# A change to a kernel

A Trainium2 kernel in Tile for eight cores. Each change is traced through the code before it is run; then its result is given, and at the end why.

## The inputs

From the reference program:

~~~python
D_MODEL = 1024
BATCH = 1
SEQ = 256
DEPTH = 2
HEAD_DIM = 64
A_HEADS = 4
MOBA_BLOCK = 256
MOBA_TOPK = 3
MOBA_Q_CHUNK = 128
B_HEADS = 8
B_KV_HEADS = 2
WINDOW = 128
C_HEADS = 4
SB_Q_BLOCK = 128
MEM_LEN = 256
X_HEADS = 4
X_HEAD_DIM = 128
D_FF = 2816
N_EXPERTS = 8
TOP_K = 2
D_FF_EXPERT = 3584
ROPE_THETA = 10000.0
EPS = 1e-6
N_BRANCH = 3
A_W = A_HEADS * HEAD_DIM
B_QW = B_HEADS * HEAD_DIM
B_KVW = B_KV_HEADS * HEAD_DIM
C_W = C_HEADS * HEAD_DIM
X_W = X_HEADS * X_HEAD_DIM
IN_W = 3 * A_W + B_QW + 2 * B_KVW + 3 * C_W + N_BRANCH * D_MODEL
N_DENSE = (DEPTH + 1) // 2
N_MOE = DEPTH // 2
kernel_name = "hybrid_moba_swa_stickbreak_gated_moe"
F32 = jnp.float32
_drawn_inputs = setup_float32
def setup_float32(seed: int = 0) -> dict:
    key = jax.random.key(0)
    ks = jax.random.split(key, 24)
    def w(k, shape, fan_in):
        return jax.random.normal(k, shape, F32) * (fan_in ** -0.5)
    def gain(k, shape):
        return 1.0 + 0.02 * jax.random.normal(k, shape, F32)
    return {
        "x": jax.random.normal(ks[0], (BATCH, SEQ, D_MODEL), F32),
        "mem": jax.random.normal(ks[1], (BATCH, MEM_LEN, D_MODEL), F32),
        "norm_mix": gain(ks[2], (DEPTH, D_MODEL)),
        "w_in": w(ks[3], (DEPTH, D_MODEL, IN_W), D_MODEL),
        "w_proj_a": w(ks[4], (DEPTH, A_W, D_MODEL), A_W),
        "w_proj_b": w(ks[5], (DEPTH, B_QW, D_MODEL), B_QW),
        "w_proj_c": w(ks[6], (DEPTH, C_W, D_MODEL), C_W),
        "w_mix_out": w(ks[7], (DEPTH, D_MODEL, D_MODEL), D_MODEL),
        "sinks": 0.5 * jax.random.normal(ks[8], (DEPTH, B_HEADS), F32),
        "norm_cross": gain(ks[9], (DEPTH, D_MODEL)),
        "norm_mem": gain(ks[10], (DEPTH, D_MODEL)),
        "w_xq": w(ks[11], (DEPTH, D_MODEL, X_W), D_MODEL),
        "w_xkv": w(ks[12], (DEPTH, D_MODEL, 2 * X_W), D_MODEL),
        "w_xo": w(ks[13], (DEPTH, X_W, D_MODEL), X_W),
        "norm_ffn": gain(ks[14], (DEPTH, D_MODEL)),
        "ffn_gate": w(ks[15], (N_DENSE, D_MODEL, D_FF), D_MODEL),
        "ffn_up": w(ks[16], (N_DENSE, D_MODEL, D_FF), D_MODEL),
        "ffn_down": w(ks[17], (N_DENSE, D_FF, D_MODEL), D_FF),
        "moe_router": w(ks[18], (N_MOE, D_MODEL, N_EXPERTS), D_MODEL),
        "moe_gate": w(ks[19], (N_MOE, N_EXPERTS, D_MODEL, D_FF_EXPERT), D_MODEL),
        "moe_up": w(ks[20], (N_MOE, N_EXPERTS, D_MODEL, D_FF_EXPERT), D_MODEL),
        "moe_down": w(ks[21], (N_MOE, N_EXPERTS, D_FF_EXPERT, D_MODEL), D_FF_EXPERT),
        "final_norm": gain(ks[22], (D_MODEL,)),
    }
def setup_float32(seed=0):
    import zlib
    import numpy as np
    out = dict(_drawn_inputs(seed))
    spreads = {}
    factors = {'sinks': 4.112,
     'norm_cross': 4.447,
     'norm_mem': 2.782,
     'final_norm': 7.996,
     'norm_ffn': 2.719}
    for name, (base, spread) in spreads.items():
        noise = np.random.default_rng([zlib.crc32(name.encode()), seed]).standard_normal(out[name].shape)
        drawn = base * np.exp(spread * noise) if base else spread * noise
        out[name] = jnp.asarray(drawn.astype(out[name].dtype))
    for name, factor in factors.items():
        out[name] = (out[name] * factor).astype(out[name].dtype)
    return out
def setup_inputs():
    return {k: jnp.asarray(v).astype(jnp.bfloat16) for k, v in setup_float32(0).items()}
~~~

## The kernel

This version passes the check below. Parts that the changes do not touch are left out, as marked.

~~~python
import numpy as np
import concourse.bass as bass
from concourse import mybir
BF = mybir.dt.bfloat16
F32 = mybir.dt.float32
F16 = mybir.dt.float16
ACT = mybir.ActivationFunctionType
OP = mybir.AluOpType
AX = mybir.AxisListType
GROUPS = [list(range(8))]
EPS = 1e-6
NEG = -1e30
# ... lines 13 to 23 left out
def make_consts():
# ... lines 25 to 28 left out
    half = 32
    inv = 10000.0 ** (-np.arange(half, dtype=np.float32) / half)
# ... lines 31 to 37 left out
    rope = np.concatenate([ctab * qs, stab * qs], axis=1)
# ... lines 39 to 50 left out
    return ident, perm, rope, masks, mb
def kernel(tc, ins, outs):
    nc = tc.nc
    import ml_dtypes
    ident, perm, rope, masks, mb = make_consts()
    d_ip = nc.inline_tensor(np.concatenate([ident, perm], axis=1).astype(np.float16), name="c_ip")
    d_rope = nc.inline_tensor(rope, name="c_rope")
# ... lines 58 to 62 left out
    d_mb = nc.inline_tensor(mb.astype(ml_dtypes.bfloat16), name="c_mb")
    V, S, G, PE, SP = nc.vector, nc.scalar, nc.gpsimd, nc.tensor, nc.sync
    sp_pid = nc.sync.partition_id()
    sp_half = nc.sync.snap(sp_pid % 2)
    sp_h2 = nc.sync.snap(sp_pid // 2)
    sp_h4 = nc.sync.snap(sp_pid // 4)
    pe_half = nc.tensor.snap(nc.tensor.partition_id() % 2)
# ... lines 70 to 75 stand in the diff
        wp = es.enter_context(tc.sbuf_pool(name="wp", bufs=1))
        ap = es.enter_context(tc.sbuf_pool(name="ap", bufs=1))
        pp = es.enter_context(tc.psum_pool(name="pp", bufs=1))
        banks = list(range(8))
        turn = [0]
        def ps(name="ps", bank=None):
            if bank is None:
                bank = banks[turn[0] % len(banks)]
                turn[0] += 1
            return pp.tile([128, 512], F32, name=name, tag="b%d" % bank)
# ... lines 86 to 95 left out
        x_tok = ap.tile([32, 1024], BF, name="x_tok", tag="mm")
# ... lines 97 to 99 left out
        I16, PERM = ip[:, 0:128], ip[:, 128:256]
        A = nc.scalar
        grow = cp.tile([72, 128], BF, name="grow")
        for i, nm in enumerate(("norm_mix", "norm_cross", "norm_mem", "norm_ffn")):
            A.dma_start(out=grow[16 * i:16 * i + 16, :], in_=ins[nm].rearrange("l (k p) -> (l k) p", p=128))
        A.dma_start(out=grow[64:72, :], in_=ins["final_norm"].rearrange("(k p) -> k p", p=128))
        W = {}
        def alloc_layer(l):
            W["qkv", l] = wt_([128, 8, 9, 64], "wqkv%d" % l, 0)
            W["gate", l] = wt_([128, 8, 384], "wgate%d" % l, 9216)
            W["proj", l] = wt_([128, 8, 1024], "wproj%d" % l, 16384)
# ... lines 111 to 114 left out
        def q_qkv(l, order):
# ... lines 116 to 119 left out
            for j in order:
                job(lambda j=j: wdma(W["qkv", l][:, :, j, :], w[:, :, bass.ds(offs[j], 64)]))
        def q_gate(l):
            w = ins["w_in"][l].rearrange("(k p) n -> p k n", p=128)
            for h in range(4):
                job(lambda h=h: wdma(W["gate", l][:, 2 * h:2 * h + 2], w[:, 2 * h:2 * h + 2, bass.ds(2304 + sp_pid * 384, 384)]))
        def q_rows(key, l, src, k0, kn, step):
            v = src.rearrange("(k p) n -> p k n", p=128)
            for k in range(0, kn, step):
                job(lambda k=k: wdma(W[key, l][:, k0 + k:k0 + k + step], v[:, k:k + step, :]))
# ... lines 130 to 139 left out
        def q_xkv(l):
            src = ins["w_xkv"][l].rearrange("(k p) n -> p k n", p=128)
            for i in range(2):
                job(lambda i=i: wdma(W["xkv", l][:, :, i, :], src[:, :, bass.ds(512 * i + sp_h2 * 128, 128)]))
        alloc_layer(0)
        rp = cp.tile([128, 2, 256], F32, name="rp")
        mk = cp.tile([128, 512], BF, name="mk")
        mbt = [cp.tile([128, 386], BF, name="mb%d" % l) for l in range(2)]
        mem_tok = ap.tile([128, 2, 1024], BF, name="mem_tok", tag="rec")
        q_qkv(0, (2, 3, 0, 1, 4, 5, 6, 7, 8))
        A.dma_start(out=rp[:], in_=d_rope[:].rearrange("p (a n) -> p a n", a=2))
# ... lines 151 to 164 left out
        for i, nm in enumerate(("ffn_gate", "ffn_up")):
# ... lines 166 to 176 left out
        def q_moe(i):
            c, w = i // 3, i % 3
            cs = slice(c * 512, (c + 1) * 512)
            if w == 2:
                src = ins["moe_down"][0, 0, cs, :].rearrange("(k p) n -> p k n", p=128)
                for h in range(4):
                    job(lambda h=h: wdma(mw[i][:, h:h + 1], src[:, h:h + 1]))
            else:
                src = ins[("moe_gate", "moe_up")[w]][0, 0, :, cs].rearrange("(k p) n -> p k n", p=128)
# ... lines 186 to 193 left out
        islot = cp.tile([128, 2], F32, name="islot")
        G.iota(islot[:], pattern=[[128, 2]], base=0, channel_multiplier=1, allow_small_or_imprecise_dtypes=True)
        ones = cp.tile([128, 128], BF, name="ones")
        V.memset(ones[:], 1.0)
        ones32 = cp.tile([128, 128], F32, name="ones32")
        V.memset(ones32[:], 1.0)
# ... lines 200 to 203 left out
        obuf = cp.tile([128, 8, 2, 32], F16, name="obuf")
        G.memset(obuf[:], 0.0)
        cbuf = cp.tile([128, 8, 32], F16, name="cbuf")
        G.memset(cbuf[:], 0.0)
        pgn = ps("pgn")
        PE.matmul(pgn[:, 0:72], grow[:], I16[0:72, 0:72], start=True, stop=True)
        gn = cp.tile([128, 9, 8], F32, name="gn")
        V.tensor_copy(gn[:].rearrange("p a b -> p (a b)"), pgn[:, 0:72])
        gains = {nm: gn[:, 2 * i:2 * i + 2, :] for i, nm in enumerate(("norm_mix", "norm_cross", "norm_mem", "norm_ffn"))}
# ... lines 213 to 218 left out
        def exchange2(d1, s1, p1, d2, s2, p2):
            with tc.collective(replica_groups=GROUPS, shared_outs=[d1, d2], sems=2) as cc:
                r1, r2 = cc.sems
                i1 = cc.remote_dma_broadcast_einops(d1, s1, remote_sem=r1, **p1)
                i2 = cc.remote_dma_broadcast_einops(d2, s2, remote_sem=r2, **p2)
                cc.wait_inc(r1, i1, acquire=[d1])
                cc.wait_inc(r2, i2, acquire=[d2])
        GATHER = dict(repeat="R p f -> S p R f")
        A2A = dict(rearrange="R p S f -> S p R f")
        def allgather(dst, src):
            exchange(dst, src, repeat="R p f -> S p R f")
        def alltoall(dst, src):
            exchange(dst, src, rearrange="R p S f -> S p R f")
        def square(xt, tag):
            sq = ap.tile([128, 8, 32], BF, name="sq" + tag, tag="sq")
            S.activation(sq[:], xt, ACT.Square)
            return sq
        def rstd_from(sq, tag, mul=1.0):
            p = ps()
            for k in range(8):
                PE.matmul(p[0:32, 0:1], sq[:, k, :], ones[:, 0:1], start=(k == 0), stop=(k == 7))
            v = ap.tile([32, 1], F32, name="v" + tag, tag="v")
# ... lines 241 to 256 stand in the diff
            for m in range(2):
                i = V.tensor_copy(hp[:, :, m * 128:(m + 1) * 128].rearrange("p k (r t) -> p k r t", t=32),
                              h4[:, 4 * m:4 * m + 4].rearrange("p r k t -> p k r t"))
            return hp, i
        def transpose_in(tok, tag):
            p = ps()
            for k in range(8):
                PE.matmul(p[:, k * 32:(k + 1) * 32], tok[:, k * 128:(k + 1) * 128], I16[0:32, 0:32], start=True, stop=True)
            t = cp.tile([128, 8, 32], F32, name="xT" + tag, tag="xres", bufs=2)
            V.tensor_copy(t[:].rearrange("p k t -> p (k t)"), p[:, 0:256])
# ... lines 267 to 272 stand in the diff
        hall = ap.tile([128, 8, 8, 32], F16, name="hall", tag="hall")
        allgather(hall[:].rearrange("p r k t -> p r (k t)"), flat(h))
        mem = {}
        kv = {}
        def mem_prep():
            mT = cp.tile([128, 8, 256], BF, name="mT")
            for k2 in range(4):
                p = ps("pmT")
                for i in range(2):
                    for m in range(2):
                        PE.matmul(p[:, i * 256 + m * 128:i * 256 + (m + 1) * 128], mem_tok[:, m, (k2 * 2 + i) * 128:(k2 * 2 + i + 1) * 128], I16, start=True, stop=True)
                S.copy(mT[:, k2 * 2:k2 * 2 + 2, :].rearrange("p a b -> p (a b)"), p[:, 0:512])
            msq = ap.tile([128, 8, 256], BF, name="msq", tag="send")
            S.activation(msq[:], mT[:], ACT.Square)
            pms = ps("pms")
            for m in range(2):
                for k in range(8):
                    PE.matmul(pms[:, m:m + 1], msq[:, k, m * 128:(m + 1) * 128], ones[:, 0:1], start=(k == 0), stop=(k == 7))
            rv = ap.tile([128, 2], F32, name="rvm", tag="rvm")
            V.tensor_scalar(rv[:], pms[:, 0:2], 1.0 / 1024, EPS, OP.mult, OP.add)
            rmem = cp.tile([128, 258], F32, name="rmem")
            G.tensor_tensor(rmem[:, 256:258], rv[:], pw[:, 0:2], OP.pow)
            rdg = ap.tile([128, 2, 128], F32, name="rdg", tag="th")
            pmr = ps("pmr")
            for m in range(2):
                V.tensor_scalar(rdg[:, m, :], I16, rmem[:, 256 + m:257 + m], None, OP.mult)
                PE.matmul(pmr[:, m * 128:(m + 1) * 128], ones32[:], rdg[:, m, :], start=True, stop=True)
            V.tensor_copy(rmem[:, 0:256], pmr[:, 0:256])
            mem["T"], mem["r"] = mT, rmem
        def mem_split(l):
            mT = mem["T"]
            mhi = ap.tile([128, 8, 256], BF, name="mhi%d" % l, tag="mhi")
            mlo = ap.tile([128, 8, 256], BF, name="mlo%d" % l, tag="mlo")
            for k in range(8):
                g = gains["norm_mem"][:, l, k:k + 1]
                S.activation(mhi[:, k], mT[:, k], ACT.Copy, scale=g)
                V.scalar_tensor_tensor(mlo[:, k], mT[:, k], g, mhi[:, k], OP.mult, OP.subtract)
            mem["hi"], mem["lo"] = mhi, mlo
        def mem_mm(l):
            wkv = W["xkv", l]
            rmem = mem["r"]
            mhi, mlo = mem["hi"], mem["lo"]
            p = ps()
            for i, z in enumerate((mhi, mlo)):
# ... lines 317 to 319 left out
            V.tensor_tensor(kx[:], p[:, 0:256], rmem[:, 0:256], OP.mult)
            vx = cp.tile([128, 2, 128], F16, name="vx%d" % l)
            p2 = ps()
            for m in range(2):
                for i, z in enumerate((mhi, mlo)):
                    for k in range(8):
                        PE.matmul(p2[:, m * 128:(m + 1) * 128], z[:, k, m * 128:(m + 1) * 128], wkv[:, k, 1, :], start=(i == 0 and k == 0), stop=(i == 1 and k == 7))
                S.activation(vx[:, m, :], p2[:, m * 128:(m + 1) * 128], ACT.Copy, scale=rmem[:, 256 + m:257 + m])
            return kx, vx
        def split_gain(xt, g, tag):
            xg = ap.tile([128, 8, 32], F32, name="xs" + tag, tag="xg")
            V.tensor_tensor(xg[:], xt[:], g.unsqueeze(2).to_broadcast([128, 8, 32]), OP.mult)
            hi = ap.tile([128, 8, 32], BF, name="xhi" + tag, tag="xhi")
            S.copy(hi[:], xg[:])
            lo = ap.tile([128, 8, 32], BF, name="xlo" + tag, tag="xlo")
            V.tensor_tensor(lo[:], xg[:], hi[:], OP.subtract)
            return xg, hi, lo
        dm = cp.tile([128, 1], F32, name="dm")
        def dummy(f, src):
            S.activation(dm[0:src.shape[0]], src, f)
        def softmax_T(p, lo, hi, keytiles, tag, bank, scale=1.0):
            n = hi - lo
            nm = ap.tile([128, 1], F32, name="nm" + tag, tag="nm" + tag)
            V.tensor_reduce(nm[:], p[:, lo:hi], AX.X, OP.max, negate=True)
            e = ap.tile([128, n], F16, name="e" + tag, tag="e" + tag)
            sm = ap.tile([128, 1], F32, name="sm" + tag, tag="sm" + tag)
            S.activation(e[:], p[:, lo:hi], ACT.Exp, bias=nm[:], scale=1.0, accum_out=sm[:])
            rv = ap.tile([128, 1], F32, name="rv" + tag, tag="rv" + tag)
            V.reciprocal(rv[:], sm[:])
            dg = ap.tile([128, 128], F16, name="dg" + tag, tag="dg" + tag)
            V.tensor_scalar(dg[:], I16, rv[:], None, OP.mult)
            for i in range(keytiles):
                PE.matmul(bank[:, i * 128:(i + 1) * 128], e[:, i * 128:(i + 1) * 128], dg[:], start=True, stop=True)
        def mixer(l, hall, xt):
            wqkv, wgate = W["qkv", l], W["gate", l]
            def hT(k):
                return hall[:, :, k, :]
            def qk(j, name):
                p = ps(name)
# ... lines 359 to 455 stand in the diff
            for kt in range(2):
                i = V.tensor_tensor(ac[0:64, kt], o4[0:64, kt, 0], o4[0:64, kt, 1], OP.add)
                V.tensor_tensor(ac[64:128, kt], o4[0:64, kt, 2], o4[0:64, kt, 3], OP.add)
            o2 = orec[:].rearrange("p (kt r) j t -> p kt r j t", r=2)
            S.copy(bt[0:64], o2[64:128, :, 0, 0, :])
# ... lines 461 to 483 stand in the diff
                for k in range(8):
                    PE.matmul(pm[:, j * 32:(j + 1) * 32], wmix[:, k, j * 128:(j + 1) * 128], m16[:, k, :], start=(k == 0), stop=(k == 7))
            xn = cp.tile([128, 8, 32], F32, name="xm%d" % l, tag="xres", bufs=2)
            V.tensor_tensor(flat(xn), flat(xt), pm[:, 0:256], OP.add)
            return xn
        def cross(l, xt):
# ... lines 490 to 503 stand in the diff
            qr = ap.tile([128, 8, 32], F32, name="qr", tag="qr")
            alltoall(qr[:], qs[:].rearrange("p h r t -> p (h r) t"))
            if l == 0:
                kv[0] = mem_mm(0)
            kx, vx = kv[l]
            qx = ap.tile([128, 128], F32, name="qx", tag="qx")
            i = V.tensor_copy(qx[:].rearrange("p (r t) -> p r t", t=32), qr[:, bass.ds(v_half * 4, 4), :])
            hook("qr", l, i)
            L = ps("Lx")
            PE.matmul(L[:, 0:256], qx[:], kx[:], start=True, stop=True)
            t = ps("tx")
            softmax_T(L, 0, 256, 2, "x", t[:, 0:256])
# ... lines 516 to 519 left out
            po = ps("pox")
            for i in range(2):
                PE.matmul(po[:, 0:128], vx[:, i, :], pxT[:, i, :], start=(i == 0), stop=(i == 1))
            V.tensor_copy(cbuf[:, bass.ds(v_half * 4, 4), :], po[:, 0:128].rearrange("p (s t) -> p s t", t=32))
# ... lines 524 to 527 left out
            i = V.tensor_tensor(co[:], c2[:, :, 0, :], c2[:, :, 1, :], OP.add)
            hook("crec", l, i)
            wo = W["wo", l]
            pm = ps("pwo")
            for j in range(8):
                for k in range(4):
                    PE.matmul(pm[:, j * 32:(j + 1) * 32], wo[:, k, j * 128:(j + 1) * 128], co[:, k, :], start=(k == 0), stop=(k == 3))
            xn = cp.tile([128, 8, 32], F32, name="xc%d" % l, tag="xres", bufs=2)
            V.tensor_tensor(flat(xn), flat(xt), pm[:, 0:256], OP.add)
            return xn
        def reduce_add(send, xt, name):
# ... lines 539 to 544 stand in the diff
                PE.matmul(p[:, 0:256], I16, rec[:, r, :], start=(r == 0), stop=(r == 7))
            xn = cp.tile([128, 8, 32], F32, name=name, tag="xres", bufs=2)
            i = V.tensor_tensor(flat(xn), flat(xt), p[:, 0:256], OP.add)
            hook("rec", name, i)
            return xn
        def ffn(xt):
            hf = ap.tile([128, 8, 32], F16, name="hf", tag="h")
            norm(xt[:], gains["norm_ffn"][:, 0, :], hf[:], "f0")
            fa = ap.tile([128, 8, 8, 32], F16, name="fa", tag="hall")
            allgather(fa[:].rearrange("p r k t -> p r (k t)"), flat(hf))
            hid = ap.tile([128, 3, 256], F16, name="hid", tag="mm")
            for f in range(3):
                n = 128 if f < 2 else 96
                p = ps("pf")
                for u in range(2):
                    for k in range(8):
                        i = PE.matmul(p[0:n, u * 256:(u + 1) * 256], wfg[:, k, u, f * 128:f * 128 + n], fa[:, :, k, :], start=(k == 0), stop=(k == 7))
                        if f == u == k == 0:
                            hook("fa", 0, i)
                sl = ap.tile([128, 256], F32, name="sl", tag="tg", bufs=2)
# ... lines 565 to 571 stand in the diff
                for i in range(2):
                    j = jj * 2 + i
                    for f in range(3):
                        n = 128 if f < 2 else 96
                        PE.matmul(p[:, i * 256:(i + 1) * 256], wfd[0:n, f, j * 128:(j + 1) * 128], hid[0:n, f, :], start=(f == 0), stop=(f == 2))
                dst = send[:, :, jj * 2:jj * 2 + 2, :].rearrange("p s j t -> p j s t")
                src = p[:, 0:512].rearrange("p (j s t) -> p j s t", j=2, t=32)
                if jj % 2 == 0:
                    V.tensor_copy(dst, src)
                else:
                    S.copy(dst, src)
            return reduce_add(send, xt, "xf0")
        def moe(xt):
            pf = [ps("pf%d" % i, bank=i) for i in range(3)]
            for t in pf:
                V.memset(t[:], 0.0)
# ... lines 588 to 601 stand in the diff
            V.max(mx[:], lg[:])
            df = ap.tile([32, 1], F32, name="df", tag="df")
            V.tensor_scalar(df[:], mx[:, 0:1], mx[:, 1:2], rt2[:], OP.subtract, OP.mult)
            th = ap.tile([32, 1], F32, name="th2", tag="th2")
            S.activation(th[:], df[:], ACT.Tanh, scale=0.5)
            is1 = ap.tile([32, 8], F32, name="is1", tag="is1")
            V.tensor_scalar(is1[:], lg[:], mx[:, 0:1], -0.5, OP.is_ge, OP.add)
            V.tensor_scalar(is1[:], is1[:], th[:], 0.5, OP.mult, OP.add)
            wt = ap.tile([32, 8], F32, name="wt", tag="wt")
            V.scalar_tensor_tensor(wt[:], lg[:], mx[:, 1:2], is1[:], OP.is_ge, OP.mult)
            wrec = ap.tile([32, 8], F32, name="wrec", tag="wrec")
            dummy(ACT.Silu, th[:])
            exchange2(fa[:].rearrange("p r k t -> p r (k t)"), flat(hf), GATHER, wrec[:].unsqueeze(2), wt[:].unsqueeze(2), A2A)
            hp, i = repack(fa, "f1")
            hook("fam", 1, i)
            htok = ap.tile([128, 2, 1024], BF, name="htok", tag="mhi")
            for m in range(2):
                for q in range(2):
                    p = ps("ptk")
                    for k in range(4):
                        PE.matmul(p[:, k * 128:(k + 1) * 128], hp[:, 4 * q + k, m * 128:(m + 1) * 128], I16, start=True, stop=True)
                    dst = htok[:, m, q * 512:(q + 1) * 512]
                    if q:
                        S.copy(dst, p[:])
                    else:
                        V.tensor_copy(dst, p[:])
            acc = [ps("acc%d" % i, bank=4 + i) for i in range(4)]
            banks[:] = [3]
            sel = ap.tile([32, 8], F32, name="sel", tag="sel")
            V.tensor_scalar(sel[:], wrec[:], 0.0, None, OP.is_gt)
            cum = ap.tile([32, 8], F32, name="cum", tag="cum")
            V.tensor_tensor_scan(cum[:], sel[:], sel[:], 0.0, OP.add, OP.bypass)
            tot = ap.tile([32, 1], F16, name="tot", tag="tot")
            V.tensor_copy(tot[:], cum[:, 7:8])
            pc = ps("pc")
# ... lines 637 to 641 left out
            V.scalar_tensor_tensor(off[:], sel[:], -999.0, cum[:], OP.mult, OP.add)
            pos = ap.tile([32, 8], F16, name="pos", tag="pos")
            V.tensor_scalar(pos[:], off[:], pc[0:32, 0:1], 998.0, OP.add, OP.add)
            for r in range(4):
                PE.matmul(pc[:, 8:10], shift[:, 96 - 32 * r:224 - 32 * r], pos[:, r:r + 5:4], start=(r == 0), stop=(r == 3))
# ... lines 647 to 652 left out
            for m in range(2):
                V.tensor_scalar(P[:, m, :], iota[:], psl[:, m:m + 1], None, OP.is_equal)
            X = ap.tile([128, 8, 256], BF, name="X", tag="mlo")
            for q in range(4):
# ... lines 657 to 660 left out
                dst = X[:, 2 * q:2 * q + 2, :].rearrange("p a b -> p (a b)")
                if q % 2:
                    S.copy(dst, acc[q][:])
# ... lines 664 to 667 left out
            def spread(v, name):
                d = ap.tile([32, 8, 32], F16, name="d" + name, tag="dgw")
                V.tensor_tensor(d[:], I16[0:32, 0:32].unsqueeze(1).to_broadcast([32, 8, 32]), v[:].unsqueeze(2).to_broadcast([32, 8, 32]), OP.mult)
                p = ps("p" + name)
                PE.matmul(p[:, 0:256], ones16[0:32, :], d[:], start=True, stop=True)
                t = ap.tile([128, 256], F32, name=name, tag={"wb": "qs", "pb": "qr"}[name])
# ... lines 674 to 683 stand in the diff
                    hids[c] = ap.tile([128, 4, 256], BF, name="hidm", tag="hidm", bufs=2)
                p = pf[(4 * c + f) % 3]
                for ui in range(2):
                    for k in range(8):
                        PE.matmul(sh(p[:, ui * 256:(ui + 1) * 256]), mw[3 * c + ui][:, k, f * 128:(f + 1) * 128], sh(X[:, k, :]), start=(k == 0), stop=(k == 7))
                sl = ap.tile([128, 256], F32, name="sl", tag="tg", bufs=2)
                S.activation(sl[:], p[:, 0:256], ACT.Silu)
                V.tensor_tensor(hids[c][:, f, :], sl[:], p[:, 256:512], OP.mult)
            def down(c, f):
                for j in range(8):
                    PE.matmul(sh(acc[j // 2][:, (j % 2) * 256:(j % 2) * 256 + 256]), mw[3 * c + 2][:, f, j * 128:(j + 1) * 128], sh(hids[c][:, f, :]),
                              start=(c == 0 and f == 0 and j % 2 == 0), stop=(c == 6 and f == 3), skip_group_check=True)
            for F in range(30):
                if F < 28:
                    up(F // 4, F % 4)
                    if F % 4 == 3:
                        for i in (F // 4 * 3, F // 4 * 3 + 1):
# ... lines 701 to 706 stand in the diff
                        moe_alloc(F // 4 * 3 - 1 + 15)
                        q_moe(F // 4 * 3 - 1 + 15)
            y = ap.tile([128, 8, 256], F16, name="y", tag="hp")
            for q in range(4):
                dst = y[:, 2 * q:2 * q + 2, :].rearrange("p a b -> p (a b)")
                if q % 2:
                    S.copy(dst, acc[q][:])
                else:
                    V.tensor_copy(dst, acc[q][:])
            banks[:] = list(range(8))
            yt = ap.tile([128, 2, 1024], F16, name="yt", tag="mhi")
            for q in range(2):
                for m in range(2):
                    p = ps("pyt")
                    for k in range(4):
                        PE.matmul(p[:, k * 128:(k + 1) * 128], y[:, 4 * q + k, m * 128:(m + 1) * 128], I16, start=True, stop=True)
                    dst = yt[:, m, q * 512:(q + 1) * 512]
                    if m:
                        S.copy(dst, p[:])
# ... lines 726 to 728 left out
            for jj in range(4):
                p = ps("psc")
                for i in range(2):
                    j = 2 * jj + i
                    for m in range(2):
                        PE.matmul(p[:, i * 256:(i + 1) * 256], yt[:, m, j * 128:(j + 1) * 128], PT[:, m, :], start=(m == 0), stop=(m == 1))
                dst = send[:, :, jj * 2:jj * 2 + 2, :].rearrange("p s j t -> p j s t")
                src = p[:].rearrange("p (j s t) -> p j s t", j=2, t=32)
                if jj % 2:
                    S.copy(dst, src)
# ... lines 739 to 745 left out
        def hook(name, l, inst):
            pass
        moes(0, 1)
        xt = mixer(0, hall, x0)
# ... lines 750 to 763 left out
        hall1 = ap.tile([128, 8, 8, 32], F16, name="hall1", tag="hall")
        allgather(hall1[:].rearrange("p r k t -> p r (k t)"), flat(h1))
# ... lines 766 to 772 left out
        p = ps("pout")
        for k in range(8):
            j, i = k // 2, k % 2
            PE.matmul(p[32 * j:32 * j + 32, i * 128:(i + 1) * 128], yf[:, k, :], I16, start=True, stop=True, tile_position=(0, 32 * j))
# ... lines 777 to 782 left out
~~~

## The check

Each version is built for the chip and then run in the instruction-level simulator with its race detector on. The run must end, and the outputs must be finite and agree with the reference within bounds. A version can fail by a data race, a semaphore race, a deadlock, NaN or inf, wrong values, a read of memory that it has not written, or a refusal by the build. The simulator fills memory that was never written with NaN and refuses most reads of bytes that still belong to an earlier tile. Tile gives a tile its slot at its first write; tiles of one tag take their slots in the order in which the code first writes them, while other ready work may be reordered; a deadlock over slots is found when the kernel is built. The race detector takes semaphore waits and drains, with what follows from them, as order. Queue order serves between TensorE's matmuls and transposes, except in the row-tile case below; on another engine it does not order a compute instruction's write after an earlier compute instruction's read, whatever the distance. It also counts as data races, when nothing orders them, two engines on one PSUM bank and 32-partition quadrant, reads included; two matmuls from different row tiles of one tiling mode into one bank and quadrant; and two Pool instructions in which different Q7 cores both read or both write the same 16 partitions, the cores being counted from each operand's start partition. A wait on an engine's compute instruction covers its earlier compute instructions. Most reads of SBUF or PSUM bytes last written under another tensor's name are refused, padding included.

## Change 1, to the kernel above

~~~diff
--- before.py
+++ after.py
@@ -70,6 +70,7 @@
     v_pid = nc.vector.partition_id()
     v_half = nc.vector.snap(v_pid % 2)
     a_pid = nc.scalar.partition_id()
+    a_half = nc.scalar.snap(a_pid % 2)
     from contextlib import ExitStack
     with ExitStack() as es:
         cp = es.enter_context(tc.sbuf_pool(name="cp", bufs=1))
@@ -241,16 +242,18 @@
             V.tensor_scalar(v[:], p[0:32, 0:1], mul / 1024, mul * EPS, OP.mult, OP.add)
             r = ap.tile([32, 1], F32, name="r" + tag, tag="r")
             G.tensor_tensor(r[:], v[:], pw[0:32, 0:1], OP.pow)
-            dg = ap.tile([32, 32], F32, name="rd" + tag, tag="rd")
-            V.tensor_scalar(dg[:], I16[0:32, 0:32], r[:], None, OP.mult)
-            p2 = ps()
-            PE.matmul(p2[:, 0:32], ones32[0:32, :], dg[:], start=True, stop=True)
-            return r, p2[:, 0:32]
+            def finish():
+                dg = ap.tile([32, 32], F32, name="rd" + tag, tag="rd")
+                V.tensor_scalar(dg[:], I16[0:32, 0:32], r[:], None, OP.mult)
+                p2 = ps()
+                PE.matmul(p2[:, 0:32], ones32[0:32, :], dg[:], start=True, stop=True)
+                return p2[:, 0:32]
+            return r, finish
         def norm(xt, g, out, tag):
             sq = square(xt, tag)
             xg = ap.tile([128, 8, 32], F32, name="xg" + tag, tag="xg")
             V.tensor_tensor(xg[:], xt, g.unsqueeze(2).to_broadcast([128, 8, 32]), OP.mult)
-            _, r = rstd_from(sq, tag)
+            r = rstd_from(sq, tag)[1]()
             V.tensor_tensor(out, xg[:], r.unsqueeze(1).to_broadcast([128, 8, 32]), OP.mult)
         def repack(h4, tag):
             hp = ap.tile([128, 8, 256], F16, name="hp" + tag, tag="hp")
@@ -267,6 +270,7 @@
             return t
         def flat(t):
             return t[:].rearrange("p a b -> p (a b)")
+        es.enter_context(tc.manual_schedule(engines={mybir.EngineType.PE, mybir.EngineType.Activation, mybir.EngineType.DVE}))
         x0 = transpose_in(x_tok, "x")
         h = ap.tile([128, 8, 32], F16, name="h", tag="h")
         norm(x0[:], gains["norm_mix"][:, 0, :], h[:], "m0")
@@ -359,97 +363,133 @@
                 for k in range(8):
                     PE.matmul(p[:, 0:256], wqkv[:, k, j:j + 2, :], hT(k), start=(k == 0), stop=(k == 7))
                 return p
-            def rope_of(p, tag, qdst, kdst, half):
-                cs = ap.tile([128, 2, 256], F16, name="cs" + tag, tag="cs" + tag)
-                V.tensor_tensor(cs[:, 0, :], p[:, 0:256], rp[:, 0, :], OP.mult)
-                V.tensor_tensor(cs[:, 1, :], p[:, 0:256], rp[:, 1, :], OP.mult)
-                p2 = ps("rope" + tag)
-                PE.matmul(p2[:, 0:256], I16, cs[:, 0, :], start=True, stop=False)
-                PE.matmul(p2[:, 0:256], PERM, cs[:, 1, :], start=False, stop=True)
-                S.copy(kdst, p2[64:128, 0:256])
-                if half:
-                    V.tensor_copy(qdst, p2[0:64, bass.ds(v_half * 128, 128)])
-                else:
-                    V.tensor_copy(qdst, p2[0:64, 0:256])
             qA = ap.tile([64, 128], F16, name="qA", tag="qA")
             kA = ap.tile([64, 256], F16, name="kA", tag="kA")
             qB = ap.tile([64, 256], F16, name="qB", tag="qB")
             kB = ap.tile([64, 256], F16, name="kB", tag="kB")
             qC = ap.tile([64, 128], F16, name="qC", tag="qC")
             kC = ap.tile([64, 256], F16, name="kC", tag="kC")
-            pB = qk(2, "pB")
-            rope_of(pB, "B", qB[:], kB[:], False)
-            pA = qk(0, "pA")
-            rope_of(pA, "A", qA[:], kA[:], True)
-            pC = qk(4, "pC")
-            V.tensor_scalar(qC[:], pC[0:64, bass.ds(v_half * 128, 128)], 0.125, None, OP.mult)
-            S.copy(kC[:], pC[64:128, 0:256])
-            hp, ri = repack(hall, "m%d" % l)
-            hook("hall", l, ri)
-            pv = ps("pv")
-            for m in range(2):
-                for k in range(8):
-                    PE.matmul(pv[:, m * 192:(m + 1) * 192], hp[:, k, m * 128:(m + 1) * 128], wqkv[:, k, 6:9, :], start=(k == 0), stop=(k == 7))
             vv = ap.tile([128, 2, 192], F16, name="vv", tag="vv")
-            S.copy(vv[:].rearrange("p a b -> p (a b)"), pv[:, 0:384])
-            LB = ps("LB")
-            PE.matmul(LB[:, 0:386], I16, mbt[l][:], start=True, stop=False)
-            PE.matmul(LB[:, 0:128], qB[:, 0:128], kB[:, 0:128], start=False, stop=False)
-            PE.matmul(LB[:, 129:385], qB[:, 128:256], kB[:, 0:256], start=False, stop=True)
-            LA = ps("LA")
-            PE.matmul(LA[:, 0:256], I16, mk[:, 0:256], start=True, stop=False)
-            PE.matmul(LA[:, 0:256], qA[:], kA[:], start=False, stop=True)
-            LC = ps("LC")
-            PE.matmul(LC[:, 0:256], I16, mk[:, 256:512], start=True, stop=False)
-            PE.matmul(LC[:, 0:256], qC[:], kC[:], start=False, stop=True)
             gsend = ap.tile([128, 8, 3, 32], F16, name="gsend", tag="gsend")
-            def gate(j):
+            pT = ap.tile([128, 7, 128], F16, name="pT", tag="pT")
+            sc = ap.tile([128, 257], F32, name="sc", tag="sc")
+            tgs = {}
+            def gate_mm(j):
                 p = ps("pg")
                 for k in range(8):
                     PE.matmul(p[:, 0:256], wgate[:, k, j * 128:(j + 1) * 128], hT(k), start=(k == 0), stop=(k == 7))
-                tg = ap.tile([128, 256], F32, name="tg", tag="tg", bufs=2)
-                S.activation(tg[:], p[:, 0:256], ACT.Tanh, scale=0.5)
-                V.tensor_scalar(gsend[:, :, j, :], tg[:].rearrange("p (s t) -> p s t", t=32), 0.5, 0.5, OP.mult, OP.add)
-            pT = ap.tile([128, 7, 128], F16, name="pT", tag="pT")
-            t1 = ps("t1")
-            softmax_T(LB, 0, 129, 1, "b0", t1[:, 0:128])
-            softmax_T(LB, 129, 386, 2, "b1", t1[:, 128:384])
-            V.tensor_copy(pT[:, 0:3, :].rearrange("p a b -> p (a b)"), t1[:, 0:384])
-            gate(0)
-            t2 = ps("t2")
-            softmax_T(LA, 0, 256, 2, "a", t2[:, 0:256])
-            gate(1)
+                tgs[j] = p
+            def gate_act(j):
+                p = tgs[j]
+                tgs[j] = ap.tile([128, 256], F32, name="tg", tag="tg", bufs=2)
+                S.activation(tgs[j][:], p[:, 0:256], ACT.Tanh, scale=0.5)
+            def gate_out(j):
+                V.tensor_scalar(gsend[:, :, j, :], tgs[j][:].rearrange("p (s t) -> p s t", t=32), 0.5, 0.5, OP.mult, OP.add)
+            def rope_cs(p, tag):
+                cs = ap.tile([128, 2, 256], F16, name="cs" + tag, tag="cs" + tag)
+                V.tensor_tensor(cs[:, 0, :], p[:, 0:256], rp[:, 0, :], OP.mult)
+                V.tensor_tensor(cs[:, 1, :], p[:, 0:256], rp[:, 1, :], OP.mult)
+                return cs
+            def rope_mm(cs, tag):
+                p2 = ps("rope" + tag)
+                PE.matmul(p2[:, 0:256], I16, cs[:, 0, :], start=True, stop=False)
+                PE.matmul(p2[:, 0:256], PERM, cs[:, 1, :], start=False, stop=True)
+                return p2
+            LB, LA, LC = ps("LB"), ps("LA"), ps("LC")
+            PE.matmul(LB[:, 0:386], I16, mbt[l][:], start=True, stop=False)
+            PE.matmul(LA[:, 0:256], I16, mk[:, 0:256], start=True, stop=False)
+            PE.matmul(LC[:, 0:256], I16, mk[:, 256:512], start=True, stop=False)
+            V.memset(sc[:, 256:257], 1.0)
+            hp, _ = repack(hall, "m%d" % l)
+            pB = qk(2, "pB")
+            csB = rope_cs(pB, "B")
+            pC = qk(4, "pC")
+            S.copy(kC[:], pC[64:128, 0:256])
+            S.mul(qC[:], pC[0:64, bass.ds(a_half * 128, 128)], 0.125)
+            pA = qk(0, "pA")
+            csA = rope_cs(pA, "A")
+            PE.matmul(LC[:, 0:256], qC[:], kC[:], start=False, stop=True)
             th = ap.tile([128, 256], F32, name="th", tag="th")
             S.activation(th[:], LC[:, 0:256], ACT.Tanh, scale=0.5)
+            rB = rope_mm(csB, "B")
+            S.copy(kB[:], rB[64:128, 0:256])
+            S.copy(qB[:], rB[0:64, 0:256])
+            pv = ps("pv")
+            def v_mm(m):
+                for k in range(8):
+                    PE.matmul(pv[:, m * 192:(m + 1) * 192], hp[:, k, m * 128:(m + 1) * 128], wqkv[:, k, 6:9, :], start=(k == 0), stop=(k == 7))
+            v_mm(0)
             kp = ap.tile([128, 256], F32, name="kp", tag="kp")
             V.tensor_scalar(kp[:], th[:], -0.5, 0.5, OP.mult, OP.add)
-            sc = ap.tile([128, 257], F32, name="sc", tag="sc")
-            V.memset(sc[:, 256:257], 1.0)
+            rA = rope_mm(csA, "A")
+            S.copy(kA[:], rA[64:128, 0:256])
+            V.tensor_copy(qA[:], rA[0:64, bass.ds(v_half * 128, 128)])
+            PE.matmul(LB[:, 0:128], qB[:, 0:128], kB[:, 0:128], start=False, stop=False)
+            PE.matmul(LB[:, 129:385], qB[:, 128:256], kB[:, 0:256], start=False, stop=True)
+            parts = {"b0": (LB, 0, 129), "b1": (LB, 129, 386), "a": (LA, 0, 256)}
+            nm, e, sm, dg = {}, {}, {}, {}
+            def sm_max(t):
+                L, lo, hi = parts[t]
+                nm[t] = ap.tile([128, 1], F32, name="nm" + t, tag="nm" + t)
+                V.tensor_reduce(nm[t][:], L[:, lo:hi], AX.X, OP.max, negate=True)
+            def sm_exp(t):
+                L, lo, hi = parts[t]
+                e[t] = ap.tile([128, hi - lo], F16, name="e" + t, tag="e" + t)
+                sm[t] = ap.tile([128, 1], F32, name="sm" + t, tag="sm" + t)
+                S.activation(e[t][:], L[:, lo:hi], ACT.Exp, bias=nm[t][:], scale=1.0, accum_out=sm[t][:])
+            def sm_diag(t):
+                rv = ap.tile([128, 1], F32, name="rv" + t, tag="rv" + t)
+                V.reciprocal(rv[:], sm[t][:])
+                dg[t] = ap.tile([128, 128], F16, name="dg" + t, tag="dg" + t)
+                V.tensor_scalar(dg[t][:], I16, rv[:], None, OP.mult)
+            sm_max("b0")
+            sm_max("b1")
+            v_mm(1)
+            PE.matmul(LA[:, 0:256], qA[:], kA[:], start=False, stop=True)
+            sm_max("a")
+            sm_exp("b0")
+            sm_exp("b1")
             V.tensor_tensor_scan(sc[:, 255::-1], kp[:, ::-1], kp[:, ::-1], 1.0, OP.mult, OP.bypass)
+            sm_exp("a")
+            gate_mm(0)
+            S.copy(vv[:].rearrange("p a b -> p (a b)"), pv[:, 0:384])
+            gate_act(0)
+            sm_diag("b0")
+            sm_diag("b1")
             wC = ap.tile([128, 256], F16, name="wC", tag="wC")
             V.tensor_tensor(wC[:], sc[:, 1:257], sc[:, 0:256], OP.subtract)
+            sm_diag("a")
+            t1, t2 = ps("t1"), ps("t2")
+            PE.matmul(t1[:, 0:128], e["b0"][:, 0:128], dg["b0"][:], start=True, stop=True)
+            for i in range(2):
+                PE.matmul(t1[:, 128 + i * 128:256 + i * 128], e["b1"][:, i * 128:(i + 1) * 128], dg["b1"][:], start=True, stop=True)
             for i in range(2):
                 PE.matmul(t2[:, 256 + i * 128:384 + i * 128], wC[:, i * 128:(i + 1) * 128], I16, start=True, stop=True)
+            for i in range(2):
+                PE.matmul(t2[:, i * 128:(i + 1) * 128], e["a"][:, i * 128:(i + 1) * 128], dg["a"][:], start=True, stop=True)
+            V.tensor_copy(pT[:, 0:3, :].rearrange("p a b -> p (a b)"), t1[:, 0:384])
             S.copy(pT[:, 3:7, :].rearrange("p a b -> p (a b)"), t2[:, 0:512])
-            gate(2)
-            po = ps("po")
-            PE.matmul(po[64:128, 0:128], vv[:, 0, 64:128], pT[:, 0, :], start=True, stop=True)
+            gate_out(0)
+            gate_mm(1)
+            po, po2 = ps("po"), ps("po2")
+            PE.matmul(po2[64:128, 0:128], vv[:, 0, 64:128], pT[:, 0, :], start=True, stop=True)
             for i in range(2):
-                PE.matmul(po[64:128, 128:256], vv[:, i, 64:128], pT[:, 1 + i, :], start=(i == 0), stop=(i == 1))
+                PE.matmul(po2[64:128, 128:256], vv[:, i, 64:128], pT[:, 1 + i, :], start=(i == 0), stop=(i == 1))
             for i in range(2):
                 PE.matmul(po[0:64, 0:128], vv[:, i, 0:64], pT[:, 3 + i, :], start=(i == 0), stop=(i == 1))
             for i in range(2):
                 PE.matmul(po[0:64, 128:256], vv[:, i, 128:192], pT[:, 5 + i, :], start=(i == 0), stop=(i == 1))
-            S.copy(obuf[64:128, :, 0, :], po[64:128, 0:256].rearrange("p (s t) -> p s t", t=32))
-            for j in range(2):
-                V.tensor_copy(obuf[0:64, bass.ds(v_half * 4, 4), j, :], po[0:64, j * 128:(j + 1) * 128].rearrange("p (s t) -> p s t", t=32))
+            S.copy(obuf[64:128, :, 0, :], po2[64:128, 0:256].rearrange("p (s t) -> p s t", t=32))
+            V.tensor_copy(obuf[0:64, bass.ds(v_half * 4, 4), :, :].rearrange("p s j t -> p j s t"), po[0:64, 0:256].rearrange("p (j s t) -> p j s t", j=2, t=32))
+            gate_act(1)
+            gate_out(1)
+            gate_mm(2)
+            gate_act(2)
+            gate_out(2)
             orec = ap.tile([128, 8, 2, 32], F16, name="orec", tag="orec")
             grec = ap.tile([128, 24, 32], F16, name="grec", tag="grec")
             exchange2(orec[:].rearrange("p r j t -> p r (j t)"), obuf[:].rearrange("p r j t -> p r (j t)"), A2A,
                       grec[:].rearrange("p (r j) t -> p r (j t)", r=8), gsend[:].rearrange("p s j t -> p s (j t)"), A2A)
-            if l == 0:
-                mem_prep()
-                mem_split(0)
             ac = ap.tile([128, 2, 2, 32], F16, name="ac", tag="ac")
             bt = ap.tile([128, 4, 32], F16, name="bt", tag="bt")
             o4 = orec[:].rearrange("p (kt r) j t -> p kt r j t", r=4)
@@ -461,23 +501,21 @@
             S.copy(bt[64:128], o2[64:128, :, 1, 0, :])
             hook("orec", l, i)
             wproj = W["proj", l]
-            yab = ps("yab")
-            yc = ps("yc")
-            for j in range(8):
-                cs_ = slice(j * 128, (j + 1) * 128)
-                for k in range(4):
-                    PE.matmul(yab[:, 256 + j * 32:288 + j * 32], wproj[:, 2 + k, cs_], bt[:, k, :], start=(k == 0), stop=(k == 3))
-                for k in range(2):
-                    PE.matmul(yab[:, j * 32:(j + 1) * 32], wproj[:, k, cs_], ac[:, k, 0, :], start=(k == 0), stop=(k == 1))
-                for k in range(2):
-                    PE.matmul(yc[:, j * 32:(j + 1) * 32], wproj[:, 6 + k, cs_], ac[:, k, 1, :], start=(k == 0), stop=(k == 1))
-            mm = ap.tile([128, 3, 256], F32, name="mm", tag="mm")
+            ys = [ps("y%d" % i) for i in range(3)]
             gf = grec[:].rearrange("p a t -> p (a t)")
-            V.tensor_tensor(mm[:, 0:2, :].rearrange("p a b -> p (a b)"), yab[:, 0:512], gf[:, 0:512], OP.mult)
-            V.tensor_tensor(mm[:, 2, :], yc[:, 0:256], gf[:, 512:768], OP.mult)
-            V.tensor_tensor(mm[:, 0, :], mm[:, 0, :], mm[:, 1, :], OP.add)
+            mm = [ap.tile([128, 256], F16, name="mm%d" % i, tag="mm%d" % i) for i in range(4)]
             m16 = ap.tile([128, 8, 32], F16, name="m16", tag="m16")
-            V.tensor_tensor(flat(m16), mm[:, 0, :], mm[:, 2, :], OP.add)
+            for br, rhs, k0, kn in ((0, lambda k: ac[:, k, 0, :], 0, 2), (2, lambda k: ac[:, k, 1, :], 6, 2), (1, lambda k: bt[:, k, :], 2, 4)):
+                for j in range(8):
+                    for k in range(kn):
+                        PE.matmul(ys[br][:, j * 32:(j + 1) * 32], wproj[:, k0 + k, j * 128:(j + 1) * 128], rhs(k), start=(k == 0), stop=(k == kn - 1))
+                V.tensor_tensor(mm[br][:], ys[br][:, 0:256], gf[:, br * 256:(br + 1) * 256], OP.mult)
+                if br == 2:
+                    V.tensor_tensor(mm[3][:], mm[0][:], mm[2][:], OP.add)
+            V.tensor_tensor(flat(m16), mm[1][:], mm[3][:], OP.add)
+            if l == 0:
+                mem_prep()
+                mem_split(0)
             wmix = W["mix", l]
             pm = ps("pm")
             for j in range(8):
@@ -490,14 +528,16 @@
             wq = W["xq", l]
             sq = square(xt[:], "c%d" % l)
             _, hi, lo = split_gain(xt, gains["norm_cross"][:, l, :], "c%d" % l)
-            _, r = rstd_from(sq, "c%d" % l, 128.0)
+            rt_c, finish = rstd_from(sq, "c%d" % l, 128.0)
+            p = ps("pq")
+            for i, z in enumerate((hi, lo)):
+                for j in range(4):
+                    for k in range(8):
+                        PE.matmul(p[:, j * 32:(j + 1) * 32], wq[:, k, j * 128:(j + 1) * 128], z[:, k, :], start=(i == j == k == 0), stop=(i == 1 and k == 7), skip_group_check=True)
+                if i == 0:
+                    r = finish()
             rb = ap.tile([128, 32], F32, name="rb", tag="rb")
             V.tensor_copy(rb[:], r)
-            p = ps("pq")
-            for j in range(4):
-                for i, z in enumerate((hi, lo)):
-                    for k in range(8):
-                        PE.matmul(p[:, j * 32:(j + 1) * 32], wq[:, k, j * 128:(j + 1) * 128], z[:, k, :], start=(i == 0 and k == 0), stop=(i == 1 and k == 7))
             qs = ap.tile([128, 4, 2, 32], F32, name="qs", tag="qs")
             V.tensor_tensor(qs[:], p[:, 0:128].rearrange("p (h t) -> p h t", h=4).unsqueeze(2).to_broadcast([128, 4, 2, 32]),
                             rb[:].unsqueeze(1).unsqueeze(1).to_broadcast([128, 4, 2, 32]), OP.mult)
@@ -539,6 +579,7 @@
             rec = ap.tile([128, 8, 256], F16, name="rec", tag="rec")
             alltoall(rec[:], send[:].rearrange("p s j t -> p s (j t)"))
             if name == "xf0":
+                mem_split(1)
                 kv[1] = mem_mm(1)
             p = ps("pr")
             for r in range(8):
@@ -565,7 +606,6 @@
                 S.activation(sl[0:n], p[0:n, 0:256], ACT.Silu)
                 V.tensor_tensor(hid[0:n, f, :], sl[0:n], p[0:n, 256:512], OP.mult)
             dummy(ACT.Exp, hid[0:96, 2, 0:1])
-            mem_split(1)
             send = ap.tile([128, 8, 8, 32], F16, name="send", tag="send")
             for jj in range(4):
                 p = ps("pd")
@@ -588,14 +628,15 @@
             banks[:] = [3, 4, 5, 6, 7]
             sq = square(xt[:], "f1")
             xg, hi, lo = split_gain(xt, gains["norm_ffn"][:, 1, :], "f1")
-            rt2, r = rstd_from(sq, "f1")
-            hf = ap.tile([128, 8, 32], F16, name="hfm", tag="h")
-            V.tensor_tensor(hf[:], xg[:], r.unsqueeze(1).to_broadcast([128, 8, 32]), OP.mult)
-            fa = ap.tile([128, 8, 8, 32], F16, name="fam", tag="hall")
+            rt2, finish = rstd_from(sq, "f1")
             pr = ps("prt")
             for i, z in enumerate((hi, lo)):
                 for k in range(8):
                     PE.matmul(pr[0:32, 0:8], z[:, k, :], wr[:, k, :], start=(i == 0 and k == 0), stop=(i == 1 and k == 7))
+            r = finish()
+            hf = ap.tile([128, 8, 32], F16, name="hfm", tag="h")
+            V.tensor_tensor(hf[:], xg[:], r.unsqueeze(1).to_broadcast([128, 8, 32]), OP.mult)
+            fa = ap.tile([128, 8, 8, 32], F16, name="fam", tag="hall")
             lg = ap.tile([32, 8], F32, name="lg", tag="lg")
             V.tensor_copy(lg[:], pr[0:32, 0:8])
             mx = ap.tile([32, 8], F32, name="mx", tag="mx")
@@ -674,10 +715,6 @@
                 S.copy(t[:], p[:, 0:256])
                 return t
             PT = ap.tile([128, 2, 256], F16, name="PT", tag="pT")
-            wb = spread(wrec, "wb")
-            pb = spread(pos, "pb")
-            for q in range(2):
-                V.scalar_tensor_tensor(PT[:, q, :], pb[:], islot[:, q:q + 1], wb[:], OP.is_equal, OP.mult)
             hids = {}
             def up(c, f):
                 if f == 0:
@@ -701,6 +738,11 @@
                             if i + 15 < 21:
                                 moe_alloc(i + 15)
                                 q_moe(i + 15)
+                if F == 1:
+                    wb = spread(wrec, "wb")
+                    pb = spread(pos, "pb")
+                    for q in range(2):
+                        V.scalar_tensor_tensor(PT[:, q, :], pb[:], islot[:, q:q + 1], wb[:], OP.is_equal, OP.mult)
                 if F >= 2:
                     down((F - 2) // 4, (F - 2) % 4)
                     if F % 4 == 1 and F // 4 * 3 - 1 + 15 < 21:
~~~

### Trace

1. Hunks in diff order.
 - `a_half`: a ScalarE snap of `a_pid % 2`.
 - `rstd_from`: returns `r, finish`; the diagonal, the `ps()` and its matmul run when `finish()` is called. `norm` calls it at once.
 - `manual_schedule` is entered for PE, Activation and DVE, just before `x0`.
 - `mixer`: the rope, gate and softmax work is split into small pieces and rewritten in a hand-set order. PSUM tiles LB, LA, LC, pB, pC, pA, ropeB, pv, ropeA, pg, t1, t2, pg, po, po2, pg. `mem_prep` and `mem_split(0)` move later.
 - The tail of `mixer`: three `ys` banks, F16 tiles tagged `mm0` to `mm3`.
 - `cross`: the `pq` loops are swapped, with one `start`; `finish()` falls between the halves.
 - `mem_split(1)` moves from `ffn` into `reduce_add`, after the alltoall.
 - `moe`: the router matmuls come before `finish()`; the two `spread` calls move to `F == 1`.

2. `a_half` feeds `S.mul(qC[:], pC[0:64, bass.ds(a_half * 128, 128)], 0.125)`. For half 0 it reads columns 0..127 and for half 1 columns 128..255, inside the 256 written by `qk`. ScalarE may read PSUM, and the output is 64x128 F16 in SBUF. This one is legal.

3. `rstd_from`: does any caller read `r` before it exists? `norm` takes `[1]()`; `cross` and `moe` call `finish()` before using the result. `r` in SBUF is written by GpSimd from `v`, both SBUF, as GpSimd needs. Closed by those calls.

4. `cross`, `pq`: one `start` at i=j=k=0. It clears the bits of the whole 2 KiB bank over four quadrants, since M=128. For j=1..3 at i=0, k=0 the columns have clear bits, so they overwrite and set; every later matmul adds. The Trainium skill's PSUM page gives exactly this as a working idiom (`first_mm` only on the first matmul in the bank, disjoint columns). `finish()` takes the next bank, so its `start` clears other bits. The sums come out right.

5. `mixer` gate tiles: tag `tg` has bufs=2. tg0 is written in `gate_act(0)` and read in `gate_out(0)`; tg1 and tg2 follow in the same way. tg2 needs tg0's slot, and `gate_out(0)` is written before `gate_act(2)`. No cycle there.

6. PSUM banks in `mixer`. `ps()` takes `banks[turn[0] % len(banks)]`, with `banks = list(range(8))` (it is altered only in `moe`, which comes after both mixers), and pool `pp` has bufs=1. Let T be the turn at entry. Calls in printed order:
 - `LB, LA, LC = ps("LB"), ps("LA"), ps("LC")`: T, T+1, T+2.
 - `pB = qk(2, "pB")`: T+3. `pC`: T+4. `pA`: T+5.
 - `rB = rope_mm(csB, "B")`: T+6.
 - `pv = ps("pv")`: T+7.
 - `rA = rope_mm(csA, "A")`: T+8, which is the tag of T modulo 8, LB's bank.
 `repack` allocates no PSUM tile in its printed body, and `rope_cs` none.

7. Is LB finished when ropeA is first written? LB gets its slot at `PE.matmul(LB[:, 0:386], I16, mbt[l][:], start=True, stop=False)`, the first PE instruction of the block. Its further accessors are `PE.matmul(LB[:, 0:128], qB...)` and `PE.matmul(LB[:, 129:385], ...)`, `sm_max("b0")`, `sm_max("b1")`, `sm_exp("b0")`, `sm_exp("b1")`. All of them are printed after `rA = rope_mm(csA, "A")`. A tile's slot is released only after all its accessors, so the first matmul of ropeA has to wait for the two Exps over LB.

8. Could the order bend, so that the LB matmuls go first? Before this change PE was scheduled freely, and a matmul of LB could have been taken ahead of a stalled one. `tc.manual_schedule(engines={PE, Activation, DVE})` names PE, and its sense is that those engines keep the written order. On PE the order is: ropeB, `v_mm(0)`, ropeA (two matmuls), then `LB[:, 0:128]`. The ropeA matmul waits for the release of LB; the release waits for `LB[:, 0:128]`, which stands behind ropeA on the same engine. The Exps of ACT stand behind the reduces of DVE, which in turn need those LB matmuls. The cycle closes within PE's own order, on no particular timing, for all eight cores and already at l=0.

9. The remaining `mixer` reuses up to the third pg: the first pg at T+9 takes LA's bank; LA's last matmul precedes it on PE and `sm_exp("a")` precedes `gate_act(0)`. t1 at T+10 takes LC's bank, read by the Tanh long before. t2 takes pB's, the second pg pC's, po pA's, po2 ropeB's, the third pg pv's, whose copy into `vv` is written earlier. Only ropeA collides with a live tile.

10. `po`/`po2`: B's outputs at partitions 64..127 now have their own bank; `obuf` receives both through one ACT copy and one DVE copy of shape [64, 2, 4, 32] each side. `sc[:, 256:257]` is set to 1.0 before the scan reads `kp` and writes columns 0..255, and `wC` reads all 257. Shapes agree.

11. The tail: `mm[3]` is written at br=2 from mm0 and mm2, both written earlier in order 0, 2, 1; the final add reads mm1 and mm3. Each product has one PSUM operand. `mem_split(1)` runs before `mem_mm(1)`, which reads `mem["hi"]`, and after `mem_mm(0)` in `cross`, the last reader of the old mhi and mlo.

12. `moe`: `spread` at F=1 draws from `banks = [3]`, while `pf` uses 0..2 and `acc` 4..7. `PT` is first read in the scatter after the loop, behind its writes. No fault is seen there.

13. Weighing: one finding, and it stands on every schedule: ropeA is the ninth rotating PSUM tile while LB, the first, is open and its own matmuls are queued behind ropeA on an engine held to written order. The build's slot allocation should meet it before any instruction runs, as a deadlock. The doubt left is whether `manual_schedule` really fixes PE's order, since its code is not printed.

Verdict before the run: it deadlocks (chance of passing: 7 in 100).

### Result

The version deadlocked.

~~~text
concourse.bass_interp.DeadlockException: Deadlock detected!
Tile ropeA_345 (needed by I-346, InstMatmult from kernel.py::395) is waiting for a slot of tag 'b4' of pool 'pp' (bufs=1); all of that tag's slots are held by LB_281.
Tile wqkv1_683 (needed by I-690, InstDMACopy from kernel.py::91) is waiting for a slot of tag 'wqkv1' (without tag= or offset=, a tile's tag is its name) of pool 'wp' (bufs=1); live tiles on the bytes of that tag's free slots: wqkv0_124.
If the tiles on a line above must be live at the same time, raise bufs= for their tag or give some of them another tag.
If tiles on the same bytes must be live at the same time, give one of them other bytes, for example with offset= or a larger ring window.
Core 0, ins I-347, InstMatmult from kernel.py::396 deadlocked waiting for instruction I-346, InstMatmult from kernel.py::395 to start in instruction I-347
Core 0, ins I-348, InstTensorCopy from kernel.py::425 deadlocked waiting for instruction I-347, InstMatmult from kernel.py::396 to complete in instruction I-348
Core 0, ins I-349, InstTensorCopy from kernel.py::426 deadlocked waiting for instruction I-348, InstTensorCopy from kernel.py::425 to complete in instruction I-349
Core 0, ins I-349, InstTensorCopy from kernel.py::426 deadlocked waiting for instruction I-347, InstMatmult from kernel.py::396 to complete in instruction I-349
Core 0, ins I-350, InstMatmult from kernel.py::427 deadlocked waiting for instruction I-347, InstMatmult from kernel.py::396 to start in instruction I-350
Core 0, ins I-351, InstMatmult from kernel.py::428 deadlocked waiting for instruction I-350, InstMatmult from kernel.py::427 to start in instruction I-351
Core 0, ins I-353, InstTensorReduce from kernel.py::434 deadlocked waiting for instruction I-350, InstMatmult from kernel.py::427 to complete in instruction I-353
Core 0, ins I-353, InstTensorReduce from kernel.py::434 deadlocked waiting for instruction I-351, InstMatmult from kernel.py::428 to complete in instruction I-353
[cut]
~~~

## Trying a fix

Steps 6 to 8 found this fault. `ropeA_345` at I-346 waits for tag `b4`, held by `LB_281`, whose matmul I-350 waits on PE for I-347, behind I-346. The `wqkv1_683` line follows from that stall. A repair must have ropeA skip the three mask banks, to the one `pB` has left.

~~~diff
--- before.py
+++ after.py
@@ -422,4 +422,5 @@
             kp = ap.tile([128, 256], F32, name="kp", tag="kp")
             V.tensor_scalar(kp[:], th[:], -0.5, 0.5, OP.mult, OP.add)
+            turn[0] += 3
             rA = rope_mm(csA, "A")
             S.copy(kA[:], rA[64:128, 0:256])
~~~

With T the turn at entry, ropeA takes T+11, the bank of pB, whose two readers in `rope_cs` come earlier. The next tiles take the banks of pC, pA, ropeB, pv, LB, LA and LC, each after its last printed use. The rotation shifts for later code, whose printed tiles are also closed before reuse. Unprinted allocations and a race that the deadlock hid remain as risks. Chance of passing: 80 in 100.

The patched version passed the check.

The run confirms that the three skipped banks open the cycle for the check and that the shifted rotation breaks nothing there; the patched version was not run on a chip. It cures the fault and keeps the written order. "must have ropeA skip the three mask banks" is too strong: LC's Tanh is written before `rA`, so its bank would also serve; LB and LA are the open ones.

## Why change 1 failed

The rule, which the check applies when it builds the kernel, is that a slot is freed only after all accessors of its tile. A new tile on that slot must therefore not stand, on an engine held to written order, ahead of an accessor that the release needs. Before the change LB's three matmuls stood back to back, and LA, LC and `t1` were the only PSUM tiles taken before its last reader.

On a chip. The build stops while the instructions are being ordered, so no program exists and nothing reaches a chip.

The trace in hindsight. The verdict before the run was right. Steps 6 to 8 decided it and hold: the count to T+8, LB's remaining accessors, and PE's kept order. Step 8's reading of `manual_schedule` and the doubt in step 13 rested on unprinted code; the result bears out that PE keeps the written order. Step 9's recount of the later tiles also holds for the failing version; in the patched version those tiles move three banks on, and the check passes.

To carry over. When a hand-ordered schedule opens a PSUM accumulation early and closes it late, count the rotating tiles allocated in between, skipped turns included: if one of them takes the open tile's bank and is written before the closing matmuls, the reuse waits for an instruction behind it on the same engine. Count up to the last reader too: where that reader stands, on an engine held to written order, behind a use of the new tile, the same cycle closes.
